# A change to a kernel

A Trainium2 kernel in raw Bass. Each change is traced through the code before it is run; then its result is given, and at the end why.

## The inputs

From the reference program:

~~~python
D_MODEL = 1024
BATCH = 1
SEQ = 512
DEPTH = 2
DIFF_HEADS = 4
DIFF_HD = 64
DIFF_W = DIFF_HEADS * 2 * DIFF_HD
MLA_HEADS = 8
MLA_NOPE = 64
MLA_ROPE = 32
MLA_V = 64
MLA_QK = MLA_NOPE + MLA_ROPE
Q_LORA = 256
KV_LORA = 128
MLA_W = MLA_HEADS * MLA_V
ROPE_THETA = 10000.0
CONV_W = 512
CONV_K = 3
N_BRANCH = 3
PEER_HEADS = 8
N_KEYS = 128
N_EXPERTS = N_KEYS * N_KEYS
PEER_DQ = 256
PEER_DK = PEER_DQ // 2
K_SUB = 16
PEER_TOPK = 16
PEER_CHUNK = 128
PLE_DIM = 256
BLOCK_Q = 128
NORM_EPS = 1e-6
NEG_INF = -1e30
IN_SPLITS = (DIFF_W, DIFF_W, DIFF_W, Q_LORA, KV_LORA, MLA_ROPE, CONV_W, CONV_W, CONV_W, N_BRANCH * D_MODEL)
D_IN = 3 * DIFF_W + Q_LORA + KV_LORA + MLA_ROPE + 3 * CONV_W + N_BRANCH * D_MODEL
kernel_name = "hybrid_diffattn_mla_shortconv_peer"
_drawn_inputs = setup_inputs
def setup_inputs(seed: int = 0) -> dict:
    key = jax.random.key(seed)
    ks = jax.random.split(key, 30)
    L, D = DEPTH, D_MODEL
    def nrm(k, shape, scale):
        return jax.random.normal(k, shape, jnp.float32) * scale
    def gain(k, shape):
        return 1.0 + 0.05 * jax.random.normal(k, shape, jnp.float32)
    return {
        "x": nrm(ks[0], (BATCH, SEQ, D), 1.0),
        "p": nrm(ks[1], (DEPTH, BATCH, SEQ, PLE_DIM), 1.0),
        "g_mix": gain(ks[2], (L, D)),
        "w_in": nrm(ks[3], (L, D, D_IN), D ** -0.5),
        "g_diff_q": gain(ks[4], (L, DIFF_HD)),
        "g_diff_k": gain(ks[5], (L, DIFF_HD)),
        "lam_q1": nrm(ks[6], (L, DIFF_HD), 0.1),
        "lam_k1": nrm(ks[7], (L, DIFF_HD), 0.1),
        "lam_q2": nrm(ks[8], (L, DIFF_HD), 0.1),
        "lam_k2": nrm(ks[9], (L, DIFF_HD), 0.1),
        "g_diff_sub": gain(ks[10], (L, 2 * DIFF_HD)),
        "g_cq": gain(ks[11], (L, Q_LORA)),
        "w_uq": nrm(ks[12], (L, Q_LORA, MLA_HEADS * MLA_QK), Q_LORA ** -0.5),
        "g_ckv": gain(ks[13], (L, KV_LORA)),
        "w_ukv": nrm(ks[14], (L, KV_LORA, MLA_HEADS * (MLA_NOPE + MLA_V)), KV_LORA ** -0.5),
        "g_mla_q": gain(ks[15], (L, MLA_QK)),
        "g_mla_k": gain(ks[16], (L, MLA_QK)),
        "conv_w": nrm(ks[17], (L, CONV_K, CONV_W), CONV_K ** -0.5),
        "w_br_diff": nrm(ks[18], (L, DIFF_W, D), DIFF_W ** -0.5),
        "w_br_mla": nrm(ks[19], (L, MLA_W, D), MLA_W ** -0.5),
        "w_br_conv": nrm(ks[20], (L, CONV_W, D), CONV_W ** -0.5),
        "w_out": nrm(ks[21], (L, D, D), D ** -0.5),
        "g_ffn": gain(ks[22], (L, D)),
        "w_query": nrm(ks[23], (L, D, PEER_HEADS * PEER_DQ), D ** -0.5),
        "sub_keys": nrm(ks[24], (L, 2, PEER_HEADS, N_KEYS, PEER_DK), PEER_DK ** -0.5),
        "u_experts": nrm(ks[25], (L, N_EXPERTS, D), D ** -0.5),
        "v_experts": nrm(ks[26], (L, N_EXPERTS, D), PEER_HEADS ** -0.5),
        "g_ple": gain(ks[27], (L, D)),
        "w_ple_gate": nrm(ks[28], (L, D, D), D ** -0.5),
        "w_ple_proj": nrm(ks[29], (L, PLE_DIM, D), PLE_DIM ** -0.5),
    }
def setup_inputs(seed=0):
    import zlib
    import numpy as np
    out = dict(_drawn_inputs(seed))
    spreads = {}
    factors = {'g_cq': 3.529,
     'g_ckv': 2.713,
     'g_mla_q': 3.8,
     'g_mla_k': 3.265,
     'g_ple': 3.558,
     'lam_q2': 3.579}
    for name, (base, spread) in spreads.items():
        noise = np.random.default_rng([zlib.crc32(name.encode()), seed]).standard_normal(out[name].shape)
        drawn = base * np.exp(spread * noise) if base else spread * noise
        out[name] = __import__('jax').numpy.asarray(drawn.astype(out[name].dtype))
    for name, factor in factors.items():
        out[name] = (out[name] * factor).astype(out[name].dtype)
    return out
~~~

## The kernel

This version passes the check below. Parts that the changes do not touch are left out, as marked.

~~~python
from contextlib import ExitStack
import numpy as np
import concourse.bass as bass
from concourse import mybir
F32 = mybir.dt.float32
U32 = mybir.dt.uint32
ALU = mybir.AluOpType
ACT = mybir.ActivationFunctionType
AX = mybir.AxisListType.X
P = 128
D = 1024
SEQ = 512
DEPTH = 2
KT = D // P
HALF = 256
STEPS = DEPTH * SEQ // HALF
EPS = 1e-6
MASKED = -1e30
LOWEST = -3e38
DH, DHD = 4, 64
MH, MQK, MNOPE, MROPE, MV = 8, 96, 64, 32, 64
QL, KVL = 256, 128
LATENT = QL + KVL + MROPE
HEADS, TOPK = 8, 16
HP = 2 * HEADS
ROWS = HEADS * TOPK
CANDS = 4 * TOPK + (TOPK - 4) * 4
LAMBDA_INIT = [0.8 - 0.6 * float(np.exp(-0.3 * layer)) for layer in range(DEPTH)]
SLOPES = [2.0 ** (-8.0 * (h + 1) / DH) for h in range(DH)]
RING = 8
STEP_ROWS = 2 * ROWS
DIAGS = 4
BY_PE = 2
COLS = ["g_mix", "g_ple", "g_ffn", "g_dq", "g_dk", "g_dsub", "g_cq", "g_ckv", "conv"]
COL_N = dict(g_mix=KT, g_ple=KT, g_ffn=KT, g_dq=1, g_dk=1, g_dsub=1, g_cq=2, g_ckv=1, conv=12)
COL_AT, NCOL = {}, 0
for _name in COLS:
    COL_AT[_name] = NCOL
    NCOL += COL_N[_name]
W_SLOTS = 3
PLE_TILES = [2048, 2048, 1024] * 2
MIX_TILES = [2048, 2048, 2048] * 6
DENSE_TILES = ([2048] * 6 + [2048] * 6 + [2048] * 2 + [1536, 1024] + MIX_TILES + [2048] * 4
               + [2048] * HEADS)
NT_PLE, NT_DENSE = len(PLE_TILES), len(DENSE_TILES)
COUNTS = {
    "ple_norm": (8, 3, 0, 4), "ple_out": (2, 0, 2, 2),
    "x_norm": (8, 3, 0, 4), "qkv": (2, 0, 0, 0), "latent": (2, 0, 0, 0),
    "conv_c": (2, 0, 0, 0), "conv_x": (0, 0, 2, 0), "conv_b": (2, 0, 0, 0), "taps": (0, 0, 0, 15),
    "diff_sq": (0, 0, 0, 2), "diff_norm": (0, 1, 0, 3), "diff_turn": (8, 0, 0, 0),
    "diff_scores": (0, 2, 2, 2), "diff_flip": (1, 0, 0, 4), "diff_pv": (1, 0, 0, 0), "diff_sub": (1, 1, 0, 5),
    "mla_norm": (3, 5, 0, 5), "mla_up": (8, 4, 0, 0), "mla_sums": (0, 0, 0, 8), "mla_qk": (0, 1, 0, 6), "mla_rope": (0, 0, 0, 14), "mla_turn": (16, 0, 0, 0),
    "mla_scores": (0, 1, 1, 1), "mla_flip": (1, 0, 0, 1), "mla_pv": (1, 0, 0, 0), "mla_out": (1, 0, 0, 0),
    "mix_first": (2, 0, 2, 0), "mix_more": (2, 0, 2, 2), "mix_turn": (8, 0, 0, 0), "out": (0, 0, 2, 0),
    "ffn_norm": (8, 3, 0, 4), "query": (2, 0, 0, 0), "scores": (2, 0, 0, 0), "rank": (0, 0, 0, 20),
}
TOPK_OPS = [3, 16, 16, 16, 3, 3, 4]
def counts(stage):
    if stage[0] == "topk":
        part = stage[3]
        return (0, part == len(TOPK_OPS) - 1, 0, TOPK_OPS[part])
    return COUNTS[stage[0]]
COST = {
    "ple_norm": 12, "ple_out": 18, "x_norm": 12, "qkv": 14, "latent": 12, "conv_c": 7, "conv_x": 7,
    "conv_b": 7, "taps": 4, "diff_sq": 5, "diff_norm": 5, "diff_turn": 4, "diff_scores": 2, "diff_flip": 2, "diff_pv": 1,
    "diff_sub": 5, "mla_norm": 6, "mla_up": 9, "mla_sums": 7, "mla_qk": 6, "mla_rope": 8, "mla_turn": 7, "mla_scores": 2,
    "mla_flip": 1, "mla_pv": 1, "mla_out": 2, "mix_first": 21, "mix_more": 21, "mix_turn": 5, "out": 14,
    "ffn_norm": 12, "query": 6, "scores": 1, "rank": 3, "topk": 6,
}
TICKS = {"ple_out": 6, "conv_c": 2, "conv_x": 2, "conv_b": 2, "qkv": 4, "latent": 4, "mix_first": 6, "mix_more": 6,
         "out": 4, "query": 2}
PE_FREE = ("taps", "diff_sq", "diff_norm", "mla_sums", "mla_qk", "mla_rope", "rank", "topk")
class At:
    def __init__(self, base, tiles):
        self.evacs, self.act, self.taken, self.dve = base
        self.tile = tiles
def tiles_done(name, at, pairs):
    if name in ("ple_out", "mix_first", "mix_more"):
        return [("w_used", pairs + 1), ("for_act", at.evacs + 2), ("for_dve", at.taken + 2)]
    if name in ("qkv", "latent"):
        return [("w_used", pairs + 1), ("for_act", at.evacs + 2)]
    if name == "out":
        return [("w_used", pairs + 1), ("for_dve", at.taken + 2)]
    if name == "mla_up":
        return [("for_act", at.evacs + 8)] * 2
    if name == "conv_x":
        return [("for_dve", at.taken + 2)]
    return [("for_act", at.evacs + 2)]
def choice(d, t):
    return [("topk", d, t, part) for part in range(len(TOPK_OPS))]
def attention(kind, d, heads):
    out, n = [], 2 * heads
    for i in range(n + 3):
        if i < n:
            out.append((kind + "_scores", d, i))
        if 2 <= i < n + 2:
            out.append((kind + "_flip", d, i - 2))
        if i >= 3:
            out.append((kind + "_pv", d, i - 3))
    return out
def stages_of(step):
    out = []
    done = step - 1
    if step == 0:
        out += choice(0, 1)
    if done >= 0:
        out += [("ple_norm", done)] + [("ple_out", done, n) for n in range(2)]
    d = step + 1
    if d < STEPS:
        out += [("x_norm", d), ("conv_c", d, 0), ("conv_c", d, 1), ("conv_x", d, 0), ("conv_x", d, 1),
                ("conv_b", d, 0), ("conv_b", d, 1), ("taps", d)]
        out += [("qkv", d, 0), ("qkv", d, 1), ("diff_sq", d), ("diff_norm", d), ("qkv", d, 2), ("latent", d), ("diff_turn", d)]
        out += attention("diff", d, DH)
        out += [("diff_sub", d, t) for t in range(2)]
        out += [("mla_norm", d), ("mla_up", d), ("mla_sums", d), ("mla_qk", d), ("mla_rope", d), ("mla_turn", d)]
        out += attention("mla", d, MH)
        out += [("mla_out", d, t) for t in range(2)]
        for n in range(2):
            out += [("mix_first", d, n, 0), ("mix_more", d, n, 1), ("mix_more", d, n, 2)]
        out += [("mix_turn", d), ("out", d, 0), ("out", d, 1), ("ffn_norm", d)]
        for i in range(HEADS + 1):
            out += [("query", d, i)] if i < HEADS else []
            out += [("scores", d, i - 1), ("rank", d, i - 1)] if i else []
        out += choice(d, 0)
        if d:
            out += choice(d, 1)
    return out
TILES_OF = {"ple_out": 3, "qkv": 2, "latent": 2, "conv_c": 1, "conv_x": 1, "conv_b": 1, "mla_up": 2,
            "mix_first": 3, "mix_more": 3, "out": 2, "query": 1}
def timeline():
    base, tile, plan, where, done, pairs = [0, 0, 0, 0], 0, [], {}, [], 0
    for step in range(-1, STEPS + 1):
        row, served, spent = [], 0, 0.0
        stages = stages_of(step)
        with_rows = 0 <= step < STEPS
        whole = max(sum(COST[st[0]] for st in stages), 3 * STEP_ROWS)
        if step < STEPS - 1:
            whole = sum(COST[st[0]] for st in stages)
        for st in stages:
            at = At(tuple(base), tile)
            where[st] = at
            base = [a + b for a, b in zip(base, counts(st))]
            tiles = TILES_OF.get(st[0], 0)
            if tiles:
                tile += tiles
                done += tiles_done(st[0], at, pairs)
                pairs = max([n for name, n in done if name == "w_used"], default=0)
            spent += COST[st[0]]
            units = 0
            if with_rows:
                units = int(STEP_ROWS * spent / whole + 1e-9) - served
                if served < ROWS < served + units:
                    units = ROWS - served
                served += units
            row.append((st, at, units))
        plan.append((step, row, STEP_ROWS - served if with_rows else 0))
    return plan, where, done
PLAN, WHERE, TILE_DONE = timeline()
class Row:
    def __init__(self, number):
        self.number = number
        self.step, self.in_step = divmod(number, STEP_ROWS)
        self.tile, self.j = divmod(self.in_step, ROWS)
        self.slot, self.lap = number % RING, number // RING
        self.by_pe = number % BY_PE == BY_PE - 1
        self.pe_before = number // BY_PE
        self.dve_before = number - self.pe_before
        self.tiles_before = number // ROWS
        self.last = self.j == ROWS - 1
class Rows:
    def __init__(self):
        self.next = 0
    def take(self, n):
        rows = [Row(self.next + i) for i in range(n)]
        self.next += n
        return rows
def trunk(nc, a):
    ctx = ExitStack()
    with ctx:
        def sb(name, shape, dt=F32):
            return ctx.enter_context(nc.sbuf_tensor(name, shape, dt))
        def sem(name):
            return ctx.enter_context(nc.semaphore(name))
        x = sb("x", [P, 4, D])
        kept_diff_v = sb("kept_diff_v", [P, 2, 512])
        kept_diff_kT = sb("kept_diff_kT", [P, DH, HALF])
        kept_mla_kT = sb("kept_mla_kT", [P, MH, HALF])
        kept_mla_v = sb("kept_mla_v", [P, 2, 512])
        area_kv = sb("area_kv", [P, 3072])
        h_ffn = sb("h_ffn", [P, 2, D])
        ring = sb("ring", [P, RING, 2 * D])
        wt = sb("wt", [P, W_SLOTS, 2048])
        dist = sb("dist", [P, 512])
        mask = sb("mask", [P, 512])
        ident = sb("ident", [P, P])
        diag = sb("diag", [P, DIAGS, P])
        cols = sb("cols", [P, DEPTH, NCOL])
        mla_rows = sb("mla_rows", [P, DEPTH, 2, MQK])
        rope_cos = sb("rope_cos", [P, 4, MROPE])
        rope_sin = sb("rope_sin", [P, 4, MROPE])
        iota = sb("iota", [P, TOPK])
        pT = sb("pT", [P, 2, HALF])
        experts = sb("experts", [P, 2, 2, ROWS], U32)
        gate = sb("gate", [P, 2, 2, ROWS])
        dots = sb("dots", [P, ROWS])
        weight = sb("weight", [P, ROWS])
        tail = sb("tail", [P, 4, 2])
        lam = sb("lam", [P, DEPTH, 4])
        dq_gain = sb("dq_gain", [P, DEPTH])
        dsub_gain = sb("dsub_gain", [P, DEPTH])
        stats = sb("stats", [P, 128])
        scratch = sb("scratch", [P, 512])
        area_h = sb("area_h", [P, 2048])
        area_b = sb("area_b", [P, 5120])
        area_e = sb("area_e", [P, 2048])
        area_f = sb("area_f", [P, 1024])
        area_y = sb("area_y", [P, 2, 512])
        area_t = sb("area_t", [P, 3072])
        rstd_ffn = sb("rstd_ffn", [P, 2])
        hT = area_h[:, :].rearrange("p (k t) -> p k t", k=KT)
        normed = area_b[:, 0:2048].rearrange("p (t n) -> p t n", t=2)
        z = area_b[:, 0:2048].rearrange("p (c t n) -> p c t n", c=2, t=2)
        qm = area_b[:, 0:1536].rearrange("p (t h d) -> p t h d", t=2, h=MH)
        km = area_b[:, 1536:3072].rearrange("p (t h d) -> p t h d", t=2, h=MH)
        diff_qT = area_b[:, 3072:4096].rearrange("p (h t) -> p h t", h=DH)
        mla_qT = area_b[:, 3072:5120].rearrange("p (h t) -> p h t", h=MH)
        mixed = normed
        mixedT = area_b[:, 3072:5120].rearrange("p (k t) -> p k t", k=KT)
        queryT = area_b[:, 0:4096].rearrange("p (c t) -> p c t", c=HP)
        squares = area_e[:, :]
        conv_cT = area_e[:, 0:1024].rearrange("p (c t) -> p c t", c=4)
        conv_bT = area_e[:, 1024:2048].rearrange("p (c t) -> p c t", c=4)
        diff_prob = [area_e[:, 0:1024], area_e[:, 1024:2048], area_b[:, 2048:3072]]
        diff_prob = [b.rearrange("p (m k) -> p m k", m=2) for b in diff_prob]
        mla_prob = [area_e[:, 512 * b:512 * (b + 1)] for b in range(4)]
        gates = area_e[:, :].rearrange("p (b t n) -> p b t n", b=2, t=2)
        key_scores = area_e[:, :].rearrange("p (c n) -> p c n", c=HP)
# ... lines 238 to 271 left out
        ps_act = ctx.enter_context(nc.psum_tensor("ps_act", [P, 3, 512], F32))
        ps_dve = ctx.enter_context(nc.psum_tensor("ps_dve", [P, 3, 512], F32))
        ps_sum = ctx.enter_context(nc.psum_tensor("ps_sum", [P, 2, 512], F32))
# ... lines 275 to 289 left out
        experts_ready = sem("experts_ready")
        landed = [sem(f"landed{i}") for i in range(RING)]
        h_ready = sem("h_ready")
        dots_ready = sem("dots_ready")
        gelu_ready = sem("gelu_ready")
        weight_ready = sem("weight_ready")
        diag_ready = sem("diag_ready")
        dve_rows = sem("dve_rows")
        pe_rows = sem("pe_rows")
        sum_added = sem("sum_added")
        stored = sem("stored")
        def col(name, layer, i=0):
            j = COL_AT[name] + i
            return cols[:, layer, j:j + 1]
        block = ctx.enter_context(nc.Block())
        N_CONSTS = 6
        @block.sync
        def _(sp):
# ... lines 308 to 316 left out
            def load(layer, first, widths):
                nonlocal tile
                for i, width in enumerate(widths):
# ... lines 320 to 324 left out
                    tile += 1
            for step in range(-1, STEPS + 1):
                done, d = step - 1, step + 1
                if done >= 0:
                    if done >= 1:
# ... lines 330 to 355 left out
        def _(pool):
# ... lines 357 to 362 left out
            for m in (dist, mask):
                pool.affine_select(out=m[:, :], in_=m[:, :], compare_op=ALU.is_ge, fill=MASKED, base=384,
                                   pattern=[[-1, 512]], channel_multiplier=1).then_inc(consts_made, 1)
            for number in range(STEPS * STEP_ROWS):
                row = Row(number)
                if row.j == 0:
                    pool.wait_ge(experts_ready, row.tiles_before + 1)
                if number >= RING:
                    former = Row(number - RING)
                    if former.by_pe:
                        pool.wait_ge(pe_rows, former.pe_before + 1)
                    else:
                        pool.wait_ge(dve_rows, former.dve_before + 1)
                pool.indirect_dma_start(
                    ring[:, row.slot, :], None, a[f"uv{row.step // 2}"][:, :],
                    bass.IndirectOffsetOnAxis(ap=experts[:, row.step % 2, row.tile, row.j:row.j + 1], axis=0))\
                    .then_inc(landed[row.slot], 16)
        @block.scalar
        def _(act):
            n_bank = 0
            n_evac = 0
            n_op = 0
            def evac(out, in_, func=ACT.Copy, scale=1.0, last=True):
                nonlocal n_bank, n_evac, n_op
                act.wait_ge(for_act, n_bank + 1)
                ins = act.activation(out, in_, func, scale=scale)
                if last:
                    n_bank += 1
                    n_evac += 1
# ... lines 392 to 395 left out
            def bank(width=512):
                return ps_act[:, n_bank % 3, 0:width]
            def op(*args, **kw):
                nonlocal n_op
                act.activation(*args, **kw).then_inc(act_ops, 1)
                n_op += 1
            def square_sums(at, d):
                g0 = 2 * (d % 2)
                for t in range(2):
                    if t:
                        act.wait_ge(act_ops, n_op)
                    op(squares[:, 0:D], x[:, g0 + t, :], ACT.Square, accum_out=ss[:, t:t + 1])
                act.wait_ge(dve_ops, at.dve + 1)
                op(root[:, 0:2], mean_sq[:, 0:2], ACT.Sqrt)
            def norm(at, d, gain):
                act.wait_ge(dve_ops, at.dve)
                act.wait_ge(taken, at.taken)
                act.wait_ge(act_ops, at.act)
                act.wait_ge(evacs, at.evacs)
                square_sums(at, d)
                for k in range(KT):
                    evac(hT[:, k, :], bank(HALF), scale=col(gain, d // 2, k))
            def ple_norm(at, d):
                act.wait_ge(sum_added, 2 * d + 2)
                norm(at, d, "g_ple")
            def ple_out(at, d, n):
                for t in range(2):
                    act.wait_ge(taken, at.taken)
                    evac(gates[:, n, t, :], bank(), ACT.Sigmoid)
            def x_norm(at, d):
                if d < 2:
                    act.wait_ge(x_loaded[d], 16 * 2)
                norm(at, d, "g_mix")
            def qkv(at, d, n):
                for t in range(2):
                    out = diff_v[d % 2][:, t, :] if n == 2 else z[:, n, t, :]
                    evac(out, bank())
            def latents(at, d):
                for t in range(2):
                    evac(latent[:, t, :], bank(LATENT))
            def conv_c(at, d, i):
                act.wait_ge(act_ops, at.act)
                for c in range(2):
                    evac(conv_cT[:, 2 * i + c, :], bank(HALF))
            def conv_x(at, d, i):
                pass
            def conv_b(at, d, i):
                for c in range(2):
                    evac(conv_bT[:, 2 * i + c, :], bank(HALF))
            def taps(at, d):
                pass
            def diff_norm(at, d):
                act.wait_ge(dve_ops, at.dve + 1)
                op(root[:, 0:32], mean_sq[:, 0:32], ACT.Sqrt)
            def diff_turn(at, d):
                for h in range(DH):
                    evac(diff_qT[:, h, :], bank(HALF), scale=dq_gain[:, d // 2:d // 2 + 1])
                    evac(diff_kT[d % 2][:, h, :], bank(HALF), scale=col("g_dk", d // 2))
            def width_of(d, t):
                return (2 * (d % 2) + t + 1) * P
            def diff_scores(at, d, i):
                b, w = i % 3, width_of(d, i // DH)
                act.wait_ge(dve_ops, at.dve + 2)
                for m in range(2):
                    p = diff_prob[b][:, m, 0:w]
                    op(p, p, ACT.Exp, bias=neg_top[:, b, m:m + 1], accum_out=total[:, b, m:m + 1])
            def diff_flip(at, d, i):
                w = width_of(d, i // DH)
                evac(probT[:, i % 2, 0:w // P, :].rearrange("p k q -> p (k q)"), bank(w))
            def diff_pv(at, d, i):
                t, h = divmod(i, DH)
                evac(area_y[:, t, h * P:(h + 1) * P], bank(P))
            def diff_sub(at, d, t):
                act.wait_ge(dve_ops, at.dve + 3)
                op(root[:, 0:4], mean_sq[:, 0:4], ACT.Sqrt)
                evac(ydT[:, :, t * P:(t + 1) * P], bank().rearrange("p (k t) -> p k t", k=4),
                     scale=dsub_gain[:, d // 2:d // 2 + 1])
# ... lines 473 to 483 left out
            def mla_up(at, d):
                for t in range(2):
# ... lines 486 to 488 left out
                    for i in range(2):
                        part = bank().rearrange("p (h d) -> p h d", h=4)
                        evac(km[:, t, 4 * i:4 * i + 4, 0:MNOPE], part[:, :, 0:MNOPE], last=False)
                        evac(mla_v[d % 2][:, t, 256 * i:256 * (i + 1)].rearrange("p (h d) -> p h d", h=4),
                             part[:, :, MNOPE:MNOPE + MV])
            def mla_qk(at, d):
                act.wait_ge(dve_ops, at.dve)
                op(root[:, 0:32], mean_sq[:, 0:32], ACT.Sqrt)
            def mla_turn(at, d):
                for h in range(MH):
                    evac(mla_qT[0:MQK, h, :], bank(HALF)[0:MQK], scale=float(MQK) ** -0.5)
                    evac(mla_kT[d % 2][0:MQK, h, :], bank(HALF)[0:MQK])
            def mla_scores(at, d, i):
                b, w = i % 4, width_of(d, i // MH)
                act.wait_ge(dve_ops, at.dve + 1)
                p = mla_prob[b][:, 0:w]
                op(p, p, ACT.Exp, bias=neg_top[:, b, 0:1], accum_out=total[:, b, 0:1])
            def mla_flip(at, d, i):
                w = width_of(d, i // MH)
                evac(probT[:, i % 2, 0:w // P, :].rearrange("p k q -> p (k q)"), bank(w))
            def mla_pv(at, d, i):
                t, h = divmod(i, MH)
                act.wait_ge(dve_ops, WHERE[("mla_flip", d, i)].dve + 1)
                evac(area_y[:, t, h * MV:(h + 1) * MV], bank(MV), scale=inv[:, i % 4, 0:1])
            def mla_out(at, d, t):
                evac(ymT[:, :, t * P:(t + 1) * P], bank().rearrange("p (k t) -> p k t", k=4))
            def mix(at, d, n, br):
                for t in range(2):
                    act.wait_ge(taken, at.taken - (2 if br or n else 0))
                    if not (br or n):
                        act.wait_ge(act_ops, at.act)
                    evac(gates[:, (3 * n + br) % 2, t, :], bank(), ACT.Sigmoid)
            def mix_turn(at, d):
                for k in range(KT):
                    evac(mixedT[:, k, :], bank(HALF))
            def out(at, d, n):
                pass
            def ffn_norm(at, d):
                norm(at, d, "g_ffn")
            def query(at, d, i):
                for c in range(2):
                    evac(queryT[:, 2 * i + c, :], bank(HALF))
            def scores(at, d, i):
# ... lines 532 to 536 left out
                for t in range(2):
                    first = 4 * (i % 4) + 2 * t
                    evac(key_scores[:, first:first + 2, :].rearrange("p c n -> p (c n)"), bank(2 * P))
            def nothing(at, d, *more):
                pass
            def topk(at, d, t, part):
                if part == len(TOPK_OPS) - 1:
                    act.wait_ge(dve_ops, at.dve + 1)
                    op(exps, exps, ACT.Exp)
            stage = dict(ple_norm=ple_norm, ple_out=ple_out, x_norm=x_norm, qkv=qkv, latent=latents, conv_c=conv_c,
# ... lines 547 to 550 left out
                         out=out, ffn_norm=ffn_norm, query=query, scores=scores, rank=nothing, topk=topk)
            rows = Rows()
            def serve(n):
                for row in rows.take(n):
                    j = slice(row.j, row.j + 1)
                    act.wait_ge(dots_ready, row.number + 1)
                    act.activation(dots[:, j], dots[:, j], ACT.Gelu).then_inc(gelu_ready, 1)
                    act.wait_ge(gelu_ready, row.number + 1)
                    act.activation(weight[:, j], dots[:, j], ACT.Copy, scale=gate[:, row.step % 2, row.tile, j])\
                        .then_inc(weight_ready, 1)
                    if row.by_pe:
                        act.wait_ge(weight_ready, row.number + 1)
                        if row.pe_before >= DIAGS:
                            act.wait_ge(pe_rows, row.pe_before - DIAGS + 1)
                        act.activation(diag[:, row.pe_before % DIAGS, :], ident[:, :], ACT.Copy, scale=weight[:, j])\
                            .then_inc(diag_ready, 1)
            act.wait_ge(consts_loaded, 16 * N_CONSTS)
            act.wait_ge(consts_made, 5 + 1)
            act.activation(lam[:, :, 0:2], lam[:, :, 0:2], ACT.Exp).then_inc(consts_made, 1)
            for step, row, rest in PLAN:
                for (name, d, *more), at, units in row:
                    assert (n_evac, n_op) == (at.evacs, at.act), (name, d, more, n_evac, n_op, at.evacs, at.act)
                    serve(units)
                    stage[name](at, d, *more)
                serve(rest)
        @block.vector
        def _(dve):
            n_bank = 0
            n_op = 0
            def op(ins):
                nonlocal n_op
                ins.then_inc(dve_ops, 1)
                n_op += 1
            def take(ins):
                nonlocal n_bank
                ins.then_inc(taken, 1)
                n_bank += 1
            def bank(width=512):
                dve.wait_ge(for_dve, n_bank + 1)
                return ps_dve[:, n_bank % 3, 0:width]
            def link():
                dve.wait_ge(dve_ops, n_op)
            def mean(out, in_, n):
                op(dve.tensor_scalar(out, in_, 1.0 / n, EPS, ALU.mult, ALU.add))
# ... lines 595 to 607 left out
            def ple_norm(at, d):
                dve.wait_ge(sum_added, 2 * d + 2)
                norm(at, d, False)
# ... lines 611 to 620 left out
            def x_norm(at, d):
                norm(at, d, False)
            def nothing(at, d, *more):
                pass
            def conv_x(at, d, i):
                dve.wait_ge(evacs, WHERE[("conv_c", d, 1)].evacs + 2)
                for c in range(2):
                    take(dve.tensor_tensor(conv_u[:, 2 * i + c, 2:2 + HALF], bank(HALF), conv_cT[:, 2 * i + c, :],
                                           ALU.mult))
# ... lines 630 to 648 left out
            def diff_sq(at, d):
                link()
                dve.wait_ge(evacs, at.evacs)
                flat = area_b[:, 0:2048]
                op(dve.tensor_tensor(squares, flat, flat, ALU.mult))
                link()
                op(dve.tensor_reduce(ss, squares.rearrange("p (g d) -> p g d", d=DHD), AX, ALU.add))
# ... lines 656 to 664 left out
            def window(m, d, t):
                g = 2 * (d % 2) + t
                return m[:, 384 - g * P:512]
            def diff_scores(at, d, i):
                t, h = divmod(i, DH)
# ... lines 670 to 781 left out
            def mla_scores(at, d, i):
                t = i // MH
                b, w = i % 4, (2 * (d % 2) + t + 1) * P
                dve.wait_ge(evacs, WHERE[("mla_flip", d, i - 4)].evacs + 1 if i >= 4 else at.evacs)
                take(dve.tensor_tensor_reduce(mla_prob[b][:, 0:w], bank(w), window(mask, d, t), 1.0, LOWEST,
                                              ALU.add, ALU.max, top[:, b, 0:1]))
                dve.wait_ge(taken, n_bank)
                op(dve.tensor_scalar(neg_top[:, b, 0:1], top[:, b, 0:1], -1.0, None, ALU.mult))
            def mla_flip(at, d, i):
                b = i % 4
                dve.wait_ge(act_ops, WHERE[("mla_scores", d, i)].act + 1)
                op(dve.reciprocal(inv[:, b, 0:1], total[:, b, 0:1]))
# ... lines 794 to 808 left out
            def out(at, d, n):
                for t in range(2):
                    xs = x[:, 2 * (d % 2) + t, n * 512:(n + 1) * 512]
                    take(dve.tensor_tensor(xs, bank(), xs, ALU.add))
            def ffn_norm(at, d):
                norm(at, d, True)
# ... lines 815 to 829 left out
            def topk(at, d, t, part):
# ... lines 831 to 856 left out
                elif part == 3:
                    for h in range(HEADS):
                        op(dve.max_index(best_c[:, h, 8:16], best_v[:, h, 8:16], lists[:, h, :]))
                    link()
                    number = best_c.rearrange("p h k -> p (h k)")
                    place = part_f.rearrange("p c h k -> p c (h k)")
                    by_16, by_4 = part_i[:, 0, :], part_i[:, 1, :]
                    op(dve.tensor_scalar(part_u[:, 0, :], number, 4, None, ALU.logical_shift_right))
                    op(dve.tensor_scalar(part_u[:, 1, :], number, 2, None, ALU.logical_shift_right))
                    op(dve.tensor_copy(by_16, number))
                    link()
                    op(dve.tensor_copy(place, part_u[:, :, :]))
                    link()
                    op(dve.scalar_tensor_tensor(place[:, 0, :], place[:, 1, :], -12.0, place[:, 0, :], ALU.add, ALU.max))
                    link()
                    op(dve.scalar_tensor_tensor(by_4, place[:, 0, :], -4.0, by_16, ALU.mult, ALU.add))
                    op(dve.scalar_tensor_tensor(by_16, place[:, 0, :], -16.0, by_16, ALU.mult, ALU.add))
                    link()
                    op(dve.scalar_tensor_tensor(place[:, 1, :], by_4, -48.0, by_16, ALU.add, ALU.max))
                elif part < 6:
                    c = part - 4
                    op(dve.tensor_tensor(sums, part_f[:, c, :, :].unsqueeze(3).to_broadcast(shape),
                                         iota[:, :].unsqueeze(1).unsqueeze(1).to_broadcast(shape), ALU.is_equal))
                    link()
                    op(dve.tensor_tensor(sums, sums, top_f[:, :, c, :].unsqueeze(2).to_broadcast(shape), ALU.mult))
                    link()
                    op(dve.tensor_reduce(part_i[:, c, :], cand.rearrange("p (g i) -> p g i", i=TOPK), AX, ALU.add))
                else:
                    dve.scalar_tensor_tensor(experts[:, d % 2, t, :], part_i[:, 0, :], 128.0, part_i[:, 1, :],
                                             ALU.mult, ALU.add).then_inc(experts_ready, 1)
                    op(dve.tensor_tensor(exps, best_v, best_v[:, :, 0:1].to_broadcast([P, HEADS, TOPK]),
                                         ALU.subtract))
                    dve.wait_ge(act_ops, at.act + 1)
                    op(dve.tensor_reduce(esum, exps, AX, ALU.add))
                    link()
                    op(dve.reciprocal(esum, esum))
                    link()
                    op(dve.tensor_tensor(gate[:, d % 2, t, :].rearrange("p (h k) -> p h k", h=HEADS), exps,
                                         esum.unsqueeze(2).to_broadcast([P, HEADS, TOPK]), ALU.mult))
            stage = dict(ple_norm=ple_norm, ple_out=ple_out, x_norm=x_norm, qkv=nothing, latent=nothing,
                         conv_c=nothing, conv_x=conv_x, conv_b=nothing, taps=taps, diff_sq=diff_sq, diff_norm=diff_norm,
                         diff_turn=nothing, diff_scores=diff_scores, diff_flip=diff_flip, diff_pv=nothing, diff_sub=diff_sub,
                         mla_norm=mla_norm, mla_up=nothing, mla_sums=mla_sums, mla_qk=mla_qk, mla_rope=mla_rope,
                         mla_turn=nothing,
                         mla_scores=mla_scores, mla_flip=mla_flip, mla_pv=nothing, mla_out=nothing, mix_first=mix, mix_more=mix,
                         mix_turn=nothing, out=out, ffn_norm=ffn_norm, query=nothing, scores=nothing, rank=rank, topk=topk)
            rows = Rows()
            waiting = []
            ended = []
            def make_h(step):
                link()
                dve.wait_ge(taken, n_bank)
                dve.wait_ge(dots_ready, STEP_ROWS * step)
                dve.wait_ge(row_loaded, 16 * (step + 1))
                for t in range(2):
                    dve.scalar_tensor_tensor(h_ffn[:, t, :], x[:, 2 * (step % 2) + t, :], rstd_ffn[:, t:t + 1], ffn_row,
                                             ALU.mult, ALU.mult).then_inc(h_ready, 1)
            def dot(row):
                dve.wait_ge(landed[row.slot], 16 * (row.lap + 1))
                if row.j == 0:
                    dve.wait_ge(h_ready, row.tiles_before + 1)
                u = ring[:, row.slot, 0:D]
                dve.scalar_tensor_tensor(u, u, 1.0, h_ffn[:, row.tile, :], ALU.mult, ALU.mult,
                                         accum_out=dots[:, row.j:row.j + 1]).then_inc(dots_ready, 1)
            def add_row():
                row = waiting.pop(0)
                xs = x[:, 2 * (row.step % 2) + row.tile, :]
                dve.wait_ge(weight_ready, row.number + 1)
                if row.dve_before:
                    dve.wait_ge(dve_rows, row.dve_before)
                dve.scalar_tensor_tensor(xs, ring[:, row.slot, D:2 * D], weight[:, row.j:row.j + 1], xs, ALU.mult, ALU.add)\
                    .then_inc(dve_rows, 1)
            def add_sum():
                row = ended.pop(0)
                xs = x[:, 2 * (row.step % 2) + row.tile, :]
                dve.wait_ge(pe_rows, (row.number + 1) // BY_PE)
                dve.wait_ge(dve_rows, row.number + 1 - (row.number + 1) // BY_PE)
                dve.tensor_tensor(xs, ps_sum[:, :, :].rearrange("p b n -> p (b n)"), xs, ALU.add).then_inc(sum_added, 1)
            def serve(n, last=False):
                if n and ended:
                    add_sum()
                for row in rows.take(n):
                    dot(row)
                    if waiting:
                        add_row()
                    if not row.by_pe:
                        waiting.append(row)
                    if last and ended and row.j == 2:
                        add_sum()
                    if row.last:
                        ended.append(row)
                if last:
                    while waiting:
                        add_row()
                    while ended:
                        add_sum()
            dve.wait_ge(consts_loaded, 16 * N_CONSTS)
            dve.wait_ge(consts_made, 5)
            products = scratch[:, 0:4 * DHD].rearrange("p (l c d) -> p l c d", l=DEPTH, c=2)
            n_setup = 0
            def make(ins):
                nonlocal n_setup
                ins.then_inc(setup_done, 1)
                n_setup += 1
                dve.wait_ge(setup_done, n_setup)
            pairs = lam_in.rearrange("p l (c two) d -> p l c two d", two=2)
            for layer in range(DEPTH):
                make(dve.tensor_tensor(products[:, layer, :, :], pairs[:, layer, :, 0, :], pairs[:, layer, :, 1, :], ALU.mult))
            for layer in range(DEPTH):
                make(dve.tensor_reduce(lam[:, layer, 0:2], products[:, layer, :, :], AX, ALU.add))
                make(dve.tensor_scalar(dq_gain[:, layer:layer + 1], col("g_dq", layer), float(DHD) ** -0.5, None, ALU.mult))
                make(dve.tensor_scalar(dsub_gain[:, layer:layer + 1], col("g_dsub", layer), 1.0 - LAMBDA_INIT[layer],
                                       None, ALU.mult))
            dve.memset(scratch[:, 0:1], 0.0).then_inc(consts_made, 1)
            dve.wait_ge(consts_made, 7)
            for layer in range(DEPTH):
                make(dve.tensor_tensor(lam[:, layer, 2:3], lam[:, layer, 1:2], lam[:, layer, 0:1], ALU.subtract))
                make(dve.tensor_scalar(lam[:, layer, 3:4], lam[:, layer, 2:3], LAMBDA_INIT[layer], None, ALU.subtract))
            for step, row, rest in PLAN:
                with_rows = 0 <= step < STEPS
                if with_rows:
                    make_h(step)
                for (name, d, *more), at, units in row:
                    assert (n_bank, n_op) == (at.taken, at.dve), (name, d, more, n_bank, n_op, at.taken, at.dve)
                    serve(units)
                    stage[name](at, d, *more)
                if with_rows:
                    serve(rest, True)
        @block.tensor
        def _(pe):
            n_act = 0
            n_dve = 0
            n_tile = 0
            def act_bank(k=0):
                if n_act + k >= 3:
                    pe.wait_ge(evacs, n_act + k - 2)
                return ps_act[:, (n_act + k) % 3, :]
            def dve_bank(k=0):
                if n_dve + k >= 3:
                    pe.wait_ge(taken, n_dve + k - 2)
                return ps_dve[:, (n_dve + k) % 3, :]
            def to_act(ins):
                nonlocal n_act
                ins.then_inc(for_act, 1)
                n_act += 1
            def to_dve(ins):
                nonlocal n_dve
                ins.then_inc(for_dve, 1)
                n_dve += 1
            def tile(k=0):
                slot, use = (n_tile + k) % W_SLOTS, (n_tile + k) // W_SLOTS
                pe.wait_ge(w_loaded[slot], 16 * (use + 1))
                return wt[:, slot, :]
            def release(n):
                nonlocal n_tile
                n_tile += n
            rows = Rows()
            late, fresh, beat = [], [], [0, 0, 1]
            def add_row(row):
                pe.wait_ge(diag_ready, row.pe_before + 1)
                begin = row.j == BY_PE - 1
                if begin and row.tiles_before:
                    pe.wait_ge(sum_added, row.tiles_before)
                for b in range(2):
                    ins = pe.matmul(ps_sum[:, b, :], diag[:, row.pe_before % DIAGS, :],
                                    ring[:, row.slot, D + b * 512:D + (b + 1) * 512], start=begin, stop=row.last)
                ins.then_inc(pe_rows, 1)
            def add_rows(queue, n):
                for row in queue[:n]:
                    if row.by_pe:
                        add_row(row)
                del queue[:n]
            def tick():
                beat[0] += 1
                add_rows(late, len(late))
                n = len(fresh) + beat[1]
                ready = max(0, n * beat[0] // beat[2] - 2) - beat[1]
                if ready > 0:
                    beat[1] += ready
                    add_rows(fresh, ready)
            def serve(name, n):
                late.extend(fresh)
                fresh[:] = rows.take(n)
                beat[:] = [0, 0, TICKS.get(name, 1)]
                if name in PE_FREE:
                    late.extend(fresh)
                    fresh.clear()
                if name not in TICKS:
                    add_rows(late, len(late))
                    needed = [row for row in fresh if row.number <= rows.next - 1 - RING]
                    add_rows(fresh, len(needed))
            def finish(n):
                add_rows(late, len(late))
                add_rows(fresh, len(fresh))
                last = rows.take(n)
                add_rows(last, n)
            def turn_tiles(source):
                b = act_bank()
                for t in range(2):
                    s = source(t)
                    ins = pe.transpose(b[0:s.shape[1], t * P:(t + 1) * P], s, ident[:, :])
                to_act(ins)
            def norm(at, d, source):
                pe.wait_ge(dve_ops, at.dve + 4)
                for k in range(KT):
                    turn_tiles(lambda t: source[:, t, k * P:(k + 1) * P])
            def rows_by_columns(to, lhsT, banks, width=512):
                for kh in range(2):
                    w = tile(kh).rearrange("p (k n) -> p k n", k=4)
                    for t in range(2):
                        for k in range(4):
                            ins = pe.matmul(banks[t][:, 0:width], lhsT[:, 4 * kh + k, t * P:(t + 1) * P],
                                            w[:, k, 0:width], start=(kh + k == 0), stop=(kh == 1 and k == 3))
                        if (kh, t) == (0, 1):
                            ins.then_inc(w_used, 1)
                        if kh:
                            to(ins)
                        tick()
            def hT_ready(at):
                pe.wait_ge(evacs, at.evacs)
            def ple_norm(at, d):
                norm(at, d, normed)
            def ple_out(at, d, n):
                hT_ready(WHERE[("ple_out", d, 0)])
                rows_by_columns(to_act, hT, [act_bank(0), act_bank(1)])
                pe.wait_ge(pT_loaded, 16 * (d + 1))
                w = tile(2).rearrange("p (k n) -> p k n", k=4)
                for t in range(2):
                    b = dve_bank()
                    for k in range(2):
                        ins = pe.matmul(b, pT[:, k, t * P:(t + 1) * P], w[:, k, :], start=(k == 0), stop=(k == 1))
                    to_dve(ins)
                    tick()
                release(3)
            def x_norm(at, d):
                norm(at, d, normed)
            def qkv(at, d, n):
                rows_by_columns(to_act, hT, [act_bank(0), act_bank(1)])
                release(2)
            def latents(at, d):
                rows_by_columns(to_act, hT, [act_bank(0), act_bank(1)], LATENT)
                release(2)
            def columns_by_tokens(to, get_bank):
                w = tile().rearrange("p (k n) -> p k n", k=KT)
                for c in range(2):
                    b = get_bank()
                    for k in range(KT):
                        ins = pe.matmul(b[:, 0:HALF], w[:, k, c * P:(c + 1) * P], hT[:, k, :],
                                        start=(k == 0), stop=(k == KT - 1))
                    to(ins)
                    tick()
                release(1)
            def conv(at, d, i):
                hT_ready(WHERE[("conv_c", d, 0)])
                columns_by_tokens(to_act, act_bank)
            def conv_x(at, d, i):
                columns_by_tokens(to_dve, dve_bank)
            def nothing(at, d, *more):
                pass
            def diff_turn(at, d):
                pe.wait_ge(dve_ops, at.dve)
                for h in range(DH):
                    for c in range(2):
                        turn_tiles(lambda t: z[:, c, t, h * P:(h + 1) * P])
            def scores_of(b, q, keys, w):
                first = min(w, HALF)
                ins = pe.matmul(b[:, 0:first], q, keys[0][:, 0:first], start=True, stop=True)
                if w > HALF:
                    ins = pe.matmul(b[:, HALF:w], q, keys[1][:, 0:w - HALF], start=True, stop=True)
                return ins
            def diff_scores(at, d, i):
                t, h = divmod(i, DH)
# ... lines 1129 to 1134 left out
            def flip(p, blocks):
                bank = act_bank()
                for k in range(blocks):
                    ins = pe.transpose(bank[:, k * P:(k + 1) * P], p[:, k * P:(k + 1) * P], ident[:, :])
                to_act(ins)
            def times_v(i, blocks, v, h, dv, flipped):
                bank = act_bank()
                pe.wait_ge(evacs, flipped + 1)
                for k in range(blocks):
                    ins = pe.matmul(bank[:, 0:dv], probT[:, i % 2, k, :], v[k // 2][:, k % 2, h * dv:(h + 1) * dv],
                                    start=(k == 0), stop=(k == blocks - 1))
                to_act(ins)
            def diff_flip(at, d, i):
                pe.wait_ge(dve_ops, at.dve + 4)
                flip(diff_prob[i % 3][:, 0, :], 2 * (d % 2) + i // DH + 1)
            def diff_pv(at, d, i):
                t, h = divmod(i, DH)
                times_v(i, 2 * (d % 2) + t + 1, diff_v, h, P, WHERE[("diff_flip", d, i)].evacs)
            def turn_rows(t):
                bank = act_bank()
                for k in range(4):
                    ins = pe.transpose(bank[:, k * P:(k + 1) * P], area_y[:, t, k * P:(k + 1) * P], ident[:, :])
                to_act(ins)
            def diff_sub(at, d, t):
                pe.wait_ge(dve_ops, at.dve + 5)
                turn_rows(t)
            def mla_norm(at, d):
                pe.wait_ge(dve_ops, at.dve + 5)
                for k in range(3):
                    turn_tiles(lambda t: latent[:, t, k * P:(k + 1) * P])
# ... lines 1165 to 1178 left out
            def mla_turn(at, d):
                pe.wait_ge(dve_ops, at.dve)
                for h in range(MH):
                    for source in (qm, km):
                        turn_tiles(lambda t: source[:, t, h, :])
            def mla_scores(at, d, i):
                t, h = divmod(i, MH)
                w = (2 * (d % 2) + t + 1) * P
                pe.wait_ge(evacs, WHERE[("mla_turn", d)].evacs + 16)
                b = dve_bank()
                to_dve(scores_of(b, mla_qT[0:MQK, h, t * P:(t + 1) * P], [kT[0:MQK, h, :] for kT in mla_kT], w))
            def mla_flip(at, d, i):
                pe.wait_ge(act_ops, WHERE[("mla_scores", d, i)].act + 1)
                flip(mla_prob[i % 4], 2 * (d % 2) + i // MH + 1)
            def mla_pv(at, d, i):
                t, h = divmod(i, MH)
                times_v(i, 2 * (d % 2) + t + 1, mla_v, h, MV, WHERE[("mla_flip", d, i)].evacs)
            def mla_out(at, d, t):
                pe.wait_ge(evacs, at.evacs)
                turn_rows(t)
# ... lines 1199 to 1215 left out
            def mix_turn(at, d):
                pe.wait_ge(dve_ops, at.dve)
                for k in range(KT):
                    turn_tiles(lambda t: mixed[:, t, k * P:(k + 1) * P])
            def out(at, d, n):
                pe.wait_ge(evacs, at.evacs)
                rows_by_columns(to_dve, mixedT, [dve_bank(0), dve_bank(1)])
                release(2)
            def ffn_norm(at, d):
                norm(at, d, normed)
            def query(at, d, i):
                hT_ready(WHERE[("query", d, 0)])
                columns_by_tokens(to_act, act_bank)
# ... lines 1229 to 1244 left out
            pe.wait_ge(consts_loaded, 16 * N_CONSTS)
            for step, row, rest in PLAN:
                for (name, d, *more), at, units in row:
                    assert (n_act, n_dve, n_tile) == (at.evacs, at.taken, at.tile), (name, d, more)
                    serve(name, units)
                    stage[name](at, d, *more)
                finish(rest)
def _tiles(w, k, n):
    kk, nn = w.shape[0] // (k * P), w.shape[1] // n
    return w.reshape(kk, k, P, nn, n).transpose(0, 3, 2, 1, 4).reshape(kk, nn, P, k * n)
def _layer_weights(w, layer):
    out = np.zeros((NT_PLE + NT_DENSE, P, 2048), np.float32)
    at = 0
    def put(tile):
        nonlocal at
        out[at, :, :tile.shape[1]] = tile
        at += 1
    def by_rows(m, n):
        for kh in range(2):
            put(_tiles(m, 4, 512)[kh, n])
# ... lines 1265 to 1270 left out
        cut = _tiles(w_in[:, first + 512 * part:first + 512 * (part + 1)], KT, 256)
# ... lines 1272 to 1287 left out
    cut = _tiles(w["w_query"][layer], KT, 256)
    for i in range(HP // 2):
        put(cut[0, i])
    assert at == len(out)
    return out
def _layer_columns(w, layer):
    def split(v):
        return v.reshape(-1, P).T
    return np.concatenate([
        split(w["g_mix"][layer]), split(w["g_ple"][layer]), split(w["g_ffn"][layer]),
        np.tile(w["g_diff_q"][layer], 2)[:, None], np.tile(w["g_diff_k"][layer], 2)[:, None],
        w["g_diff_sub"][layer][:, None], split(w["g_cq"][layer]), split(w["g_ckv"][layer]),
        w["conv_w"][layer].reshape(-1, P).T], axis=1)
def _everywhere(v):
    return np.ascontiguousarray(np.broadcast_to(v, (P, *v.shape)))
def kernel(**inputs):
    from concourse import bacc
# ... lines 1305 to 1327 left out
    aps = {k[3:]: nc.dram_tensor(k, v.shape, F32, kind="ExternalInput").ap() for k, v in arrays.items()}
    aps["out"] = nc.dram_tensor("out_x", (4, P, D), F32, kind="ExternalOutput").ap()
    trunk(nc, aps)
    r = run_bass_kernel_spmd(nc, [arrays], core_ids=[0])
    return r.results[0]["out_x"].reshape(1, SEQ, D)
~~~

## The check

Each version is built for the chip and then run in the instruction-level simulator with its race detector on. The run must end, and the outputs must be finite and agree with the reference within bounds. A version can fail by a data race, a semaphore race, a deadlock, NaN or inf, wrong values, a read of memory that it has not written, or a refusal by the build. The simulator fills memory that was never written with NaN and refuses most reads of bytes that still belong to an earlier tile.

## Change 1, to the kernel above

~~~diff
--- before.py
+++ after.py
@@ -30,7 +30,6 @@
 RING = 8
 STEP_ROWS = 2 * ROWS
 DIAGS = 4
-BY_PE = 2
 COLS = ["g_mix", "g_ple", "g_ffn", "g_dq", "g_dk", "g_dsub", "g_cq", "g_ckv", "conv"]
 COL_N = dict(g_mix=KT, g_ple=KT, g_ffn=KT, g_dq=1, g_dk=1, g_dsub=1, g_cq=2, g_ckv=1, conv=12)
 COL_AT, NCOL = {}, 0
@@ -156,17 +155,29 @@
         plan.append((step, row, STEP_ROWS - served if with_rows else 0))
     return plan, where, done
 PLAN, WHERE, TILE_DONE = timeline()
+def shares():
+    by_pe = []
+    for step, row, rest in PLAN:
+        for (name, *more), at, units in row:
+            by_pe += [name not in TICKS] * units
+        by_pe += [i % 2 == 1 for i in range(rest)]
+    return by_pe
+BY_PE = shares()
+PE_BEFORE = [sum(BY_PE[:i]) for i in range(len(BY_PE) + 1)]
 class Row:
     def __init__(self, number):
         self.number = number
         self.step, self.in_step = divmod(number, STEP_ROWS)
         self.tile, self.j = divmod(self.in_step, ROWS)
         self.slot, self.lap = number % RING, number // RING
-        self.by_pe = number % BY_PE == BY_PE - 1
-        self.pe_before = number // BY_PE
+        self.by_pe = BY_PE[number]
+        self.pe_before = PE_BEFORE[number]
         self.dve_before = number - self.pe_before
         self.tiles_before = number // ROWS
         self.last = self.j == ROWS - 1
+        tile_at, tile_end = number - self.j, number - self.j + ROWS
+        self.pe_first = self.pe_before == PE_BEFORE[tile_at]
+        self.pe_last = self.pe_before + 1 == PE_BEFORE[tile_end]
 class Rows:
     def __init__(self):
         self.next = 0
@@ -929,8 +940,8 @@
             def add_sum():
                 row = ended.pop(0)
                 xs = x[:, 2 * (row.step % 2) + row.tile, :]
-                dve.wait_ge(pe_rows, (row.number + 1) // BY_PE)
-                dve.wait_ge(dve_rows, row.number + 1 - (row.number + 1) // BY_PE)
+                dve.wait_ge(pe_rows, PE_BEFORE[row.number + 1])
+                dve.wait_ge(dve_rows, row.number + 1 - PE_BEFORE[row.number + 1])
                 dve.tensor_tensor(xs, ps_sum[:, :, :].rearrange("p b n -> p (b n)"), xs, ALU.add).then_inc(sum_added, 1)
             def serve(n, last=False):
                 if n and ended:
@@ -1014,12 +1025,11 @@
             late, fresh, beat = [], [], [0, 0, 1]
             def add_row(row):
                 pe.wait_ge(diag_ready, row.pe_before + 1)
-                begin = row.j == BY_PE - 1
-                if begin and row.tiles_before:
+                if row.pe_first and row.tiles_before:
                     pe.wait_ge(sum_added, row.tiles_before)
                 for b in range(2):
                     ins = pe.matmul(ps_sum[:, b, :], diag[:, row.pe_before % DIAGS, :],
-                                    ring[:, row.slot, D + b * 512:D + (b + 1) * 512], start=begin, stop=row.last)
+                                    ring[:, row.slot, D + b * 512:D + (b + 1) * 512], start=row.pe_first, stop=row.pe_last)
                 ins.then_inc(pe_rows, 1)
             def add_rows(queue, n):
                 for row in queue[:n]:
@@ -1043,8 +1053,10 @@
                     fresh.clear()
                 if name not in TICKS:
                     add_rows(late, len(late))
-                    needed = [row for row in fresh if row.number <= rows.next - 1 - RING]
-                    add_rows(fresh, len(needed))
+                for queue in (late, fresh):
+                    needed = [row for row in queue if row.number <= rows.next - 1 - RING
+                              or row.pe_before < PE_BEFORE[rows.next] - DIAGS]
+                    add_rows(queue, len(needed))
             def finish(n):
                 add_rows(late, len(late))
                 add_rows(fresh, len(fresh))
~~~

### Trace

1. The diff, hunk by hunk.
- Constants: `BY_PE = 2` goes.
- `shares()` builds the list `BY_PE`, one flag per row: true in a stage whose name is not in `TICKS`, and alternating over `rest`. `PE_BEFORE` holds its prefix sums.
- `Row`: `by_pe`, `pe_before` and `dve_before` come from the lists. `pe_first` and `pe_last` are new.
- DVE `add_sum`: the wait values on `pe_rows` and `dve_rows`.
- PE `add_row`: `begin` becomes `row.pe_first` and `stop` becomes `row.pe_last`, over the two banks of `ps_sum`.
- PE `serve`: the early-drain rule covers `late` and `fresh` in every stage, with a `DIAGS` term.

2. Sizes. STEPS = 2*512/256 = 4 and STEP_ROWS = 256, so `BY_PE` needs 1024 entries. `timeline()` gives `units` plus `STEP_ROWS - served` for each step with rows, which is 256 each for steps 0 to 3. Steps -1 and 4 give zero. `PE_BEFORE` has 1025 entries and the largest index used is `tile_end` = 1024. `for (name, *more), at, units in row` unpacks every stage tuple. Indexing closes.

3. Does the diag ring of four deadlock, now that several PE rows come in sequence? ScalarE, for a PE row, waits `pe_rows` >= `row.pe_before - DIAGS + 1`. The last PE row served before a stage has `pe_before` = PE_BEFORE[rows.next] - 1, so it needs every PE row with index up to PE_BEFORE[rows.next] - 5. PE drains rows with `row.pe_before < PE_BEFORE[rows.next] - DIAGS`, which is the same set, before its own stage. The condition is monotone in row number, so `needed` is a prefix, and `add_rows(queue, len(needed))` takes the right ones. A first trip: in step 0, `topk` has cost 6 and whole is 664 (step 6), so the first stage serves int(256*6/664) = 2 rows. Both are PE rows and both sit in `late`, because `topk` is in `PE_FREE`. Next come spent 12, 4 rows; spent 18, 6 rows: the threshold is 6 - 4 = 2, so rows 0 and 1 are drained. This matches ScalarE, which needs row 0 for row 4 and row 1 for row 5.

4. Does the 8-slot `ring` stall? Pool's row r waits for row r - 8, on `pe_rows` at `former.pe_before + 1` or on `dve_rows` at `former.dve_before + 1`. PE drains numbers up to rows.next - 1 - RING. DVE keeps at most one row in `waiting`: each trip pops one and appends at most one. No lag reaches eight on the DVE side inside a run of dots.

5. Accumulation in `ps_sum`. `pe_first` is true on the row whose PE index equals PE_BEFORE at the tile's start, and `pe_last` on the tile's final PE row. The start flag is thus set once per tile in each of the two banks, which is what the Trainium skill's PSUM page asks: the first matmul of a group clears the written bits and the rest add. The wait `sum_added` >= `row.tiles_before` moves with the start row. Nothing breaks here.

6. `add_sum` now. The old rule made row j = 127 odd, hence a PE row in every tile. Which engine has it now? The rows are cut at ROWS = 128, so the stage that ends there decides. Step 0 has d = 1, and the cumulative cost runs: choice(0,1) 42; x_norm 54; conv_c, conv_x and conv_b 96; taps 100; two qkv 128; diff_sq and diff_norm 138; third qkv 152; latent 164; diff_turn 168; diff attention, 8*(2+2+1), 208; diff_sub 218; mla_norm 224; mla_up 233; mla_sums 240; mla_qk 246; mla_rope 254; mla_turn 261; mla attention, 16*(2+1+1), 325; mla_out 329; six mix 455; mix_turn 460; out 488; ffn_norm 500; query, scores and rank 580; choice(1,0) 622; choice(1,1) 664. So whole = 664.

7. The boundary: after the second `mla_out`, served = int(256*329/664) = int(126.8) = 126. At `("mix_first", 1, 0, 0)`, spent = 350 and int(256*350/664) = 134. Since 126 < 128 < 134, `units = ROWS - served` gives 2. Rows 126 and 127 therefore belong to `mix_first`, which is in `TICKS`, so `name not in TICKS` is False and both are DVE rows. The next stage, `("mix_more", 1, 0, 1)`, has spent = 371, int(256*371/664) = 143, so 15 units.

8. DVE's `serve(2)` in `mix_first`, by hand. `mla_out` rows are PE rows, so any earlier waiting row has been popped. Row 126: `dot`, `waiting` empty, append 126. Row 127: `dot`, `add_row()` pops and issues 126, then `waiting.append(row)` keeps 127, then `row.last` puts it in `ended`. `last` is False, so the closing `while waiting` does not run. State: waiting = [127], ended = [127].

9. DVE then emits the `mix_first` stage and `serve(15)`. The first lines are `if n and ended: add_sum()`. It waits `dve_rows` >= `row.number + 1 - PE_BEFORE[row.number + 1]`, which is 128 - PE_BEFORE[128]: every DVE row of the tile, 127 included. Who increments `dve_rows` the last time? Only `add_row()`, for row 127, and that is in the loop after `add_sum`, behind `dot(128)`, on the same queue. The highest reachable value is one short. DVE's stream is in order, so the wait is never met. No other engine increments `dve_rows`.

10. The rest hangs after it: `sum_added` never rises, PE's start row of the second tile stays blocked, and Pool runs out of slots. The `pe_rows` wait value, PE_BEFORE[128], is reachable, because rows 126 and 127 add nothing to it.

11. Other tile ends, briefly. Row 255 of steps 0 to 2 falls in `topk`, a PE row. In step 3, 16 rows are served in stages (4+6+6), and i = 111 and i = 239 of `rest` are odd, so PE rows. Those ends are fine; the middle of step 0 is the one met first.

12. Left out are `norm`, `mix`, `scores`, `rank` and others; the stuck wait lies wholly in printed lines and does not depend on them. Weighing: no earlier data race or illegal operand was found in the new code. The self-wait in step 9 holds on every schedule, since it follows from program order in one queue. The forecast is a hang: the vector queue waits on its own later increment halfway through the rows of step 0.

Verdict before the run: it deadlocks (chance of passing: 3 in 100).

### Result

The version deadlocked.

~~~text
DeadlockException: Deadlock detected!
simulate(): machine quiescent with 18 timeline(s) still parked — deadlock:
  core 0 I-1061: parked on SemWait { wait: SyncWait { sync_type: semaphore, id: 132, ant_name: Some("dve_rows"), wait_mode: sem_ge_imm, wait_value: Some(40), wait_reg: None }, receive_overhead_ns: 8 }
  core 0 I-13994: parked on SemWait { wait: SyncWait { sync_type: semaphore, id: 132, ant_name: Some("dve_rows"), wait_mode: sem_ge_imm, wait_value: Some(40), wait_reg: None }, receive_overhead_ns: 7 }
  core 0 I-208: parked on SemWait { wait: SyncWait { sync_type: semaphore, id: 109, ant_name: Some("w_used"), wait_mode: sem_ge_imm, wait_value: Some(19), wait_reg: None }, receive_overhead_ns: 0 }
  core 0 I-21564: parked on SemWait { wait: SyncWait { sync_type: semaphore, id: 114, ant_name: Some("evacs"), wait_mode: sem_ge_imm, wait_value: Some(285), wait_reg: None }, receive_overhead_ns: 12 }
  core 0 I-6228: parked on SemWait { wait: SyncWait { sync_type: semaphore, id: 128, ant_name: Some("dots_ready"), wait_mode: sem_ge_imm, wait_value: Some(129), wait_reg: None }, receive_overhead_ns: 8 }
[cut]
~~~

## Trying a fix

Step 9 found it: the `dve_rows` wait for 40 is 128 - PE_BEFORE[128], while row 127, the fortieth DVE row, remains in `waiting`. `add_sum` must first issue pending rows of its own tile; placing that inside it covers every call site.

~~~diff
--- before.py
+++ after.py
@@ -940,4 +940,6 @@
             def add_sum():
                 row = ended.pop(0)
+                while waiting and waiting[0].number <= row.number:
+                    add_row()
                 xs = x[:, 2 * (row.step % 2) + row.tile, :]
                 dve.wait_ge(pe_rows, PE_BEFORE[row.number + 1])
~~~

Row 127 now raises `dve_rows` to 40 before the sum waits for it, and its weight comes from ScalarE's own serving of that row. A later tile's row stays queued, so the call at `row.j == 2` is unchanged. No count or space grows. The PE drains its last rows of the tile in `mla_out`, before the DVE's sum blocks anything it needs. The remaining risk is a fault in slot reuse or left-out stages that the hang hid. Chance of passing: 88 in 100.

The patched version passed the check.

The run confirms that issuing row 127's `add_row` before the sum's waits ends the hang, and that the check finds no second fault behind it; the patched version was not run on a chip. The patch cures the fault and keeps the whole change. In the middle of step 0, where the tile ends in a DVE row, that addition and its `weight_ready` wait now come before the next tile's first `dot`. No other place needs mending.

## Why change 1 failed

The rule that decides the case is that a wait in one in-order queue can never be met by an increment that only a later instruction of that queue makes; it comes from the code's single DVE stream. Before the change the odd-row rule gave each tile's last row to the PE, and such a row is never put in `waiting`. A chip would hang too, since the Trainium skill's PSUM page calls the VectorE queue strict FIFO (not run).

The trace in hindsight. The forecast was right. Steps 7 to 9 decided it, and the recount gives the same 664, 126, 134 and 143.

Step 10 is loose in "PE's start row of the second tile stays blocked": the row never runs, but it is only served from `mix_turn` on, as the rows of the mix stages are DVE rows, and PE likely stops earlier, at the reported `evacs` wait of 285. Step 3's first trip is false: `topk` is not in `TICKS`, so the kept `add_rows(late, len(late))` drains rows 0 and 1 in the same `serve` that takes them, not two stages later; its conclusion about the diag ring stands.

Step 11 skips the middle of steps 1 and 2; there 256*335/670 = 128 puts row 127 in `mla_out`, a PE row. The deciding finding rests on printed lines alone.

To carry over. When a change lets a different engine own the last row of a tile, check that the queue has already issued that row's deferred `add_row` before it issues the tile-end wait that counts it. A fixed parity may have been the only thing keeping the deferred list empty there.
